# A change to a kernel

A Trainium2 kernel in Tile for eight cores. Each change is traced through the code before it is run; then its result is given, and at the end why.

## The inputs

From the reference program:

~~~python
D_MODEL = 1024
BATCH = 1
SEQ = 1024
DEPTH = 2
CHUNK = 64
N_MIXERS = 2
N_MLSTM = (DEPTH + 1) // 2
N_DIFF = DEPTH // 2
M_HEADS = 4
M_DK = D_MODEL // M_HEADS
M_DV = D_MODEL // M_HEADS
M_CONV = 4
M_IN_COLS = 2 * M_HEADS * M_DK + 2 * M_HEADS * M_DV + 2 * M_HEADS
D_HEADS = 8
D_HD = D_MODEL // (2 * D_HEADS)
D_VD = 2 * D_HD
D_IN_COLS = 3 * D_HEADS * D_VD
Q_BLOCK = 128
REL_BUCKETS = 32
REL_MAX_DIST = 128
D_FF = 2816
FFN_CONV = 3
LN_EPS = 1e-5
DEEPNORM_ALPHA = (2.0 * DEPTH) ** 0.25
DEEPNORM_BETA = (8.0 * DEPTH) ** -0.25
kernel_name = "hybrid_mlstm_diffattn_convffn_trunk"
_drawn_inputs = setup_float32
def setup_float32(seed: int = 0) -> dict:
    key = jax.random.key(0)
    ks = jax.random.split(key, 24)
    f32 = jnp.float32
    nrm = lambda k, shape, s: jax.random.normal(k, shape, f32) * s
    D = D_MODEL
    b_i = nrm(ks[7], (N_MLSTM, M_HEADS), 0.1)
    b_f = jnp.linspace(3.0, 6.0, M_HEADS, dtype=f32)[None, :] + nrm(ks[8], (N_MLSTM, M_HEADS), 0.1)
    return {
        "x": nrm(ks[0], (BATCH, SEQ, D), 1.0),
        "c": nrm(ks[1], (BATCH, D), 1.0),
        "w_ada": nrm(ks[2], (DEPTH, D, 6 * D), 0.1 * D ** -0.5),
        "b_ada": nrm(ks[3], (DEPTH, 6 * D), 0.02),
        "ln_g": 1.0 + nrm(ks[4], (DEPTH, 2, D), 0.02),
        "ln_b": nrm(ks[5], (DEPTH, 2, D), 0.02),
        "m_w_in": nrm(ks[6], (N_MLSTM, D, M_IN_COLS), D ** -0.5),
        "m_b_gate": jnp.concatenate([b_i, b_f], axis=-1),
        "m_conv_w": nrm(ks[9], (N_MLSTM, M_CONV, 2 * M_HEADS * M_DK), M_CONV ** -0.5),
        "m_conv_b": nrm(ks[10], (N_MLSTM, 2 * M_HEADS * M_DK), 0.02),
        "m_norm_g": 1.0 + nrm(ks[11], (N_MLSTM, M_HEADS * M_DV), 0.02),
        "m_w_out": nrm(ks[12], (N_MLSTM, M_HEADS * M_DV, D), DEEPNORM_BETA * (M_HEADS * M_DV) ** -0.5),
        "d_w_in": nrm(ks[13], (N_DIFF, D, D_IN_COLS), D ** -0.5),
        "d_lambda": nrm(ks[14], (N_DIFF, 4, D_HD), 0.1),
        "d_norm_g": 1.0 + nrm(ks[15], (N_DIFF, D_HEADS * D_VD), 0.02),
        "d_w_out": nrm(ks[16], (N_DIFF, D_HEADS * D_VD, D), DEEPNORM_BETA * (D_HEADS * D_VD) ** -0.5),
        "rel_bias": nrm(ks[17], (REL_BUCKETS, D_HEADS), 0.3),
        "f_w_up": nrm(ks[18], (DEPTH, D, 2 * D_FF), D ** -0.5),
        "f_conv_w": nrm(ks[19], (DEPTH, FFN_CONV, 2 * D_FF), FFN_CONV ** -0.5),
        "f_conv_b": nrm(ks[20], (DEPTH, 2 * D_FF), 0.02),
        "f_w_down": nrm(ks[21], (DEPTH, D_FF, D), DEEPNORM_BETA * D_FF ** -0.5),
    }
def setup_float32(seed=0):
    import zlib
    import numpy as np
    out = dict(_drawn_inputs(seed))
    spreads = {}
    factors = {'m_conv_b': 8.0, 'm_norm_g': 8.0, 'd_norm_g': 8.0, 'f_conv_b': 5.935}
    for name, (base, spread) in spreads.items():
        noise = np.random.default_rng([zlib.crc32(name.encode()), seed]).standard_normal(out[name].shape)
        drawn = base * np.exp(spread * noise) if base else spread * noise
        out[name] = __import__('jax').numpy.asarray(drawn.astype(out[name].dtype))
    for name, factor in factors.items():
        out[name] = (out[name] * factor).astype(out[name].dtype)
    return out
def setup_inputs():
    return {k: jnp.asarray(v).astype(jnp.bfloat16) for k, v in setup_float32(0).items()}
~~~

## The kernel

This version passes the check below. Parts that the changes do not touch are left out, as marked.

~~~python
import math
from contextlib import ExitStack
import numpy as np
import concourse.bass as bass
# ... lines 5 to 10 stand in the diff
ALPHA = 4.0 ** 0.25
LINIT = 0.8 - 0.6 * math.exp(-0.3)
EPS = 1e-5
NEG = -1e30
G8 = [list(range(8))]
# ... lines 16 to 35 left out
    oh[15] -= 1.0
    return oh
def _trineg():
    tri = np.where(np.arange(128)[:, None] > np.arange(128)[None, :], NEG, 0.0)
# ... lines 40 to 50 stand in the diff
            pass
def kernel(tc, ins, outs):
    nc = tc.nc
    out = outs[0]
    SP, PE, DVE, SC, PL = nc.sync, nc.tensor, nc.vector, nc.scalar, nc.gpsimd
    pid = nc.partition_id()
    head = pid // 2
    half = pid % 2
    rpar = (pid // 2) % 2
    order = {mybir.EngineType.PE, mybir.EngineType.Pool, mybir.EngineType.SP}
    with ExitStack() as es:
        cst = es.enter_context(tc.tile_pool(name="cst", bufs=1))
        wk = es.enter_context(tc.tile_pool(name="wk", bufs=2))
        rg = es.enter_context(tc.tile_pool(name="rg", bufs=1))
        pp = es.enter_context(tc.tile_pool(name="pp", bufs=1, space=bass.MemoryType.PSUM))
# ... lines 66 to 76 stand in the diff
            return rg.tile(shape, dt, name=name, offset=off)
        oh_d = nc.inline_tensor(_onehots(), name="relonehot")
        id_d = nc.inline_tensor(np.eye(128, dtype=np.float32), name="ident")
        pm = np.zeros((128, 128), np.float32)
# ... lines 81 to 87 left out
        sel_d = nc.inline_tensor(sel, name="parity")
        idb = cst.tile([128, 128], BF, name="idb")
        idf = cst.tile([128, 128], F32, name="idf")
        pmean = cst.tile([128, 128], F32, name="pmean")
        mk = cst.tile([128, 2, 128], F32, name="mk")
        self_ = cst.tile([1, 2, 128], F32, name="self")
        selb = cst.tile([1, 2, 128], BF, name="selb")
# ... lines 95 to 99 left out
        xt = [at(2048 * tb, [128, D], BF, f"x{tb}") for tb in range(8)]
        cT = cst.tile([128, 8], BF, name="cT")
        bA = cst.tile([128, 2], BF, name="bA")
        w0 = ins["m_w_in"][0]
        def wcols(start, n):
            return w0[:, bass.ds(start, n)].rearrange("(k p) n -> p k n", p=128)
        SP.dma_start(out=cT[:], in_=ins["c"][0, :].rearrange("(k p) -> p k", p=128))
# ... lines 107 to 112 stand in the diff
        wkT = at(63488, [128, 8, 256], BF, "wk")
        wv = at(67584, [128, 8, 258], BF, "wv")
        wo = at(71712, [128, 8, 256], BF, "wo")
        SP.dma_start(out=wv[:, :, 0:256], in_=wcols(2048 + head * 256, 256))
        for g in range(2):
            SP.dma_start(out=wv[:, :, 256 + g:257 + g], in_=wcols(4096 + 4 * g + head, 1))
        bg = cst.tile([128, 2, 1], BF, name="bg")
        SP.dma_start(out=bg[:], in_=ins["m_b_gate"][0].rearrange("(g h) -> g h", h=4)[:, bass.ds(head, 1)].partition_broadcast(128))
        SP.dma_start(out=wkT[:], in_=wcols(1024 + head * 256, 256))
        DVE.memset(pM[:], 0.0)
        SP.dma_start(out=pM[0:8, :], in_=ins["m_conv_w"][0].rearrange("j (s f) -> j s f", s=2)[:, :, bass.ds(head * 256, 256)])
        SP.dma_start(out=pM[8:10, :], in_=ins["m_conv_b"][0].rearrange("(s f) -> s f", s=2)[:, bass.ds(head * 256, 256)])
# ... lines 125 to 131 stand in the diff
        SP.dma_start(out=wo[:], in_=wcols(3072 + head * 256, 256))
        SP.dma_start(out=pA[0:4, :], in_=ins["b_ada"][0, bass.ds(pid * 512 + 2048, 512)].rearrange("(k p) -> k p", p=128))
        SP.dma_start(out=pA[4:10, :], in_=ins["b_ada"][1, bass.ds(pid * 768, 768)].rearrange("(k p) -> k p", p=128))
        SP.dma_start(out=pC[0:32, :], in_=ins["ln_g"].rearrange("l j (k p) -> (l j k) p", p=128))
        SP.dma_start(out=pC[32:64, :], in_=ins["ln_b"].rearrange("l j (k p) -> (l j k) p", p=128))
        wa2 = at(20480, [128, 8, 512], BF, "wa2")
        wa3 = at(28672, [128, 8, 768], BF, "wa3")
        SP.dma_start(out=wa2[:], in_=ins["w_ada"][0][:, bass.ds(pid * 512 + 2048, 512)].rearrange("(k p) n -> p k n", p=128))
        SP.dma_start(out=wa3[:], in_=ins["w_ada"][1][:, bass.ds(pid * 768, 768)].rearrange("(k p) n -> p k n", p=128))
        SP.dma_start(out=pmean[:], in_=pm_d[:])
        SP.dma_start(out=pF[0:12, :], in_=ins["f_conv_w"].rearrange("l j (s f) -> (l j) s f", s=2)[:, :, bass.ds(pid * 352, 352)])
        SP.dma_start(out=pF[12:16, :], in_=ins["f_conv_b"].rearrange("l (s f) -> (l s) f", s=2)[:, bass.ds(pid * 352, 352)])
        xres = []
        for X in range(2):
# ... lines 146 to 161 left out
        def load_wdn(l):
            wdn[l] = at(0, [128, 8, 3, D], BF, f"wdn{l}")
            for R in range(8):
# ... lines 165 to 167 left out
                ):
                    d = SP.dma_start(out=dst, in_=src)
                    tc.add_manual_dep(d.ins, last[0].name, mybir.DependencyInfo(mybir.DependencyClass.Sync, mybir.DependencyReason.DATA), reason="paced load")
                yield
        def load_ln(l, j):
            r = []
            for nm in ("ln_g", "ln_b"):
                t = cst.tile([128, 512], BF, name=nm, tag=nm, bufs=2)
                for hf in range(2):
                    SP.dma_start(out=t[hf * 64:hf * 64 + 64, :], in_=ins[nm][l, j, hf * 512:hf * 512 + 512].partition_broadcast(64))
                r.append(t)
            return r
        load_wout(0)
        load_wup(0)
        lnp0 = load_ln(0, 0)
# ... lines 183 to 190 stand in the diff
        PL.memset(one[:], 1.0)
        epsc = cst.tile([128, 2], F32, name="epsc")
        PL.memset(epsc[:], 0.0)
        PL.memset(epsc[:, 1:2], EPS)
        uT0 = at(75808, [128, 8, 1027], BF, "uT0")
        PL.memset(uT0[:, :, 0:3], 0.0)
# ... lines 197 to 199 left out
        def open_coll(outs_, n):
            state["g"] = tc.collective(replica_groups=G8, shared_outs=[t[:] for t in outs_], sems=n)
            state["cc"] = state["g"].__enter__()
            state["sems"] = list(state["cc"].sems)
        def close_coll():
            state["g"].__exit__(None, None, None)
        def send(dst, src, **pat):
            sm = state["sems"].pop(0)
            n = state["cc"].remote_dma_broadcast_einops(dst, src, remote_sem=sm, **pat)
            state["cc"].wait_inc(sm, n, acquire=[dst])
# ... lines 210 to 228 left out
        def xT(X):
            for k in range(8):
                p = mm(512, BF)
                for tb in range(4):
                    PE.transpose(p[:, tb * 128:tb * 128 + 128], xt[4 * X + tb][:, k * 128:k * 128 + 128], idb[:])
                o = uT0[:, k, 3 + X * 512:515 + X * 512]
                if k % 2:
                    SC.activation(o, p[:], ACT.Identity, bias=adaA[:, k:k + 1], scale=s0[:, k:k + 1])
                else:
                    DVE.tensor_scalar(o, p[:], s0[:, k:k + 1], adaA[:, k:k + 1], OP.mult, OP.add)
                yield
            for i in range(2):
                DVE.tensor_copy(uq[X][:, :, i, :], uT0[:, :, bass.ds(half * 128 + (X * 512 + i * 256), 131)])
# ... lines 242 to 260 left out
        def ada_rest():
# ... lines 262 to 276 left out
            coef = []
# ... lines 278 to 284 left out
            gates = []
            for i, g in enumerate((aL0[:, 0:8], aL0[:, 24:32], aL1[:, 16:24], aL1[:, 40:48])):
# ... lines 287 to 289 left out
                DVE.tensor_tensor(lo[:], g, hi[:], OP.subtract)
                gates.append((hi, lo))
            return coef, gates
        def gate_tile(hi, lo):
            p = mm()
            for k in range(8):
                o = p[(k // 4) * 64:(k // 4) * 64 + 64, (k % 4) * 128:(k % 4) * 128 + 128]
                for i, v in enumerate((hi, lo)):
                    PE.matmul(o, lhsT=v[:, k:k + 1].to_broadcast([128, 64]), rhs=idb[:], start=i == 0, stop=i == 1, skip_group_check=True)
# ... lines 299 to 304 stand in the diff
                    try:
                        next(g)
                    except StopIteration:
                        return
                yield
        def layer_norm(*a, **kw):
            return urgent(layer_norm_(*a, **kw))
        def layer_norm_(ybox, X, G1, lnp, coef, dst, final=False):
# ... lines 313 to 316 left out
            st = wk.tile([128, 6], F32, name="st", tag="st")
            DVE.bn_stats(st[:], z[:])
            mv = wk.tile([128, 2], F32, name="mv", tag="mv")
            DVE.bn_aggr(mv[:], st[:])
            DVE.scalar_tensor_tensor(mv[:, 1:2], mv[:, 0:1], mv[:, 0:1], mv[:, 1:2], OP.mult, OP.add)
            yield
            p = smt([128, 2])
            PE.matmul(p[:], lhsT=pmean[:], rhs=epsc[:], start=True, stop=False)
            PE.matmul(p[:], lhsT=pmean[:], rhs=mv[:], start=False, stop=True)
# ... lines 326 to 333 stand in the diff
                DVE.tensor_scalar(xh[:], z[:], ms[:, 0:1], ms[:, 3:4], OP.subtract, OP.mult)
                yield
                p = tpt()
                for c in range(4):
                    PE.transpose(p[:, c], xh[:, c * 128:(c + 1) * 128], idb[:])
                uo = wk.tile([128, 8, 64], BF, name="uo", tag="uo")
                cS, cB = coef
# ... lines 341 to 349 left out
            if final:
                DVE.tensor_tensor(xh[:], zf[:], lnp[1][:], OP.add)
                send(dst[:], xh[:], repeat="R p f -> S p R f")
            else:
                nx = cst.tile([128, 512], F32, name=f"xr{X}", tag=f"xr{X}")
                DVE.tensor_tensor(nx[:], zf[:], lnp[1][:], OP.add)
                xres[X] = nx
            yield
        def out_proj(l, X, lhs, ybox):
            y = mm()
# ... lines 360 to 366 stand in the diff
        for l in range(2):
            PL.memset(fhal[l][:], 0.0)
        def ffn_up(l, X, ug, hid):
            for b, (f0, n) in enumerate(FB):
                ys = []
                for s in range(2):
                    p = mm()
                    for k in range(8):
                        last[0] = PE.matmul(p[0:n, :], lhsT=wup[l][:, k, s * 352 + f0:s * 352 + f0 + n], rhs=ug[X][:, :, k, :], start=k == 0, stop=k == 7).ins
# ... lines 376 to 386 left out
                    if s == 1:
                        ge = f512()
                        SC.activation(ge[0:n, :], ys[1][0:n, :], ACT.Gelu)
                        act = wk.tile([128, 512], BF, name="act", tag="act", bufs=3)
                        DVE.tensor_tensor(act[0:n, :], ge[0:n, :], ys[0][0:n, :], OP.mult)
                        send(hid[X][b][:], act[0:n, :], rearrange="R p (S t) -> S p R t")
                    yield
        def ffn_down(l, X, hid, ybox):
            y = mm()
            for b, (_, n) in enumerate(FB):
# ... lines 397 to 403 stand in the diff
        qT = at(104736, [128, 2, 512], BF, "qT")
        V = at(106784, [128, 8, 257], BF, "V")
        P0 = [at(110912, [128, 4, 256], BF, "P0a"), at(112960, [128, 8, 256], BF, "P0b")]
        tho = [at(117056 + 1024 * X, [128, 2, 256], BF, f"tho{X}") for X in range(2)]
        nMb = [at(119104 + 1024 * X, [128, 256], F32, f"nMb{X}") for X in range(2)]
        nMd = [at(121152 + 2048 * X, [128, 2, 2, 128], F32, f"nMd{X}") for X in range(2)]
        rnM = at(125248, [1, 512], BF, "rnM")
        num = [at(126272 + 2080 * X, [128, 2, 257], F32, f"num{X}") for X in range(2)]
        rB = at(53248, [1, 512], F32, "rB")
        ra = at(55296, [1, 512], F32, "ra")
        rM = at(57344, [1, 512], F32, "rM")
        rfl = at(51200, [1, 512], F32, "rfl")
# ... lines 416 to 418 left out
        acol = cst.tile([128, 8], F32, name="acol")
        flo = [cst.tile([128, 2], F32, name=f"flo{X}") for X in range(2)]
# ... lines 421 to 427 left out
        def proj0(X):
# ... lines 429 to 438 left out
            with tc.high_priority():
                f = gt[:, :, 1]
                sm = wk.tile([128, 8], F32, name="smg", tag="smg")
# ... lines 442 to 461 left out
            def qblk(b):
                p = mm(262)
                for k in range(8):
                    last[0] = PE.matmul(p[:], lhsT=wqT[:, k, b * 128:b * 128 + 128], rhs=uq[X][:, k, :, :].rearrange("p i t -> p (i t)"), start=k == 0, stop=k == 7).ins
                w = [mpar(2 * j, b) for j in range(4)]
                xs = wk.tile([128, 2, 131], BF, name="qxs", tag="qxs")
                p3 = p[:].rearrange("p (i t) -> p i t", t=131)
                SC.copy(xs[:], p3)
                y = f512((128, 2, 128))
                SC.activation(y[:], p3[:, :, 3:131], ACT.Identity, bias=mpar(8, b), scale=w[3])
# ... lines 472 to 481 stand in the diff
                DVE.tensor_tensor_scan(rB[:], ones, row[0][:], carry[0], OP.mult, OP.add)
                DVE.tensor_tensor(ra[:], row[1][:], rB[:], OP.subtract)
                DVE.tensor_tensor_scan(rM[:], ones, ra[:], carry[1], OP.mult, OP.max)
                if X == 0:
                    DVE.tensor_copy(cr[:, 0:1], rB[:, 511:512])
                    DVE.tensor_copy(cr[:, 1:2], rM[:, 511:512])
# ... lines 488 to 519 stand in the diff
                p = mm(256)
# ... lines 521 to 526 stand in the diff
            for m in range(2 * X + 2):
                i0 = 1 if m == 2 * X + 1 else 0
                w = 256 - 128 * i0
                p = mm().rearrange("p (s n) -> p s n", s=2)
                W = wk.tile([128, 2, 256], BF, name="W", tag="W")
                for s in range(2):
                    sb = 2 * m + s
                    for b in range(2):
                        last[0] = PE.matmul(p[:, s, 0:w], lhsT=kT[:, b, sb * 128:sb * 128 + 128], rhs=qT[:, b, X * 256 + 256 - w:X * 256 + 256], start=b == 0, stop=b == 1).ins
                    a = acol[:, sb:sb + 1]
                    if m < 2 * X:
                        SC.activation(W[:, s, :], nMb[X][:], ACT.Exp, bias=a)
                    elif i0 == 0:
                        SC.activation(W[:, s, 0:128], nMd[X][:, 0, s], ACT.Exp, bias=a)
                        SC.activation(W[:, s, 128:256], nMb[X][:, 128:256], ACT.Exp, bias=a)
                    else:
                        SC.activation(W[:, s, 0:128], nMd[X][:, 1, s], ACT.Exp, bias=a)
                DVE.tensor_tensor(P0[X][:, 2 * m:2 * m + 2, 256 - w:256], p[:, :, 0:w], W[:, :, 0:w], OP.mult)
                yield
        def av0(X, hrecv):
            ssq = wk.tile([128, 4], F32, name="ssq", tag="ssq")
            for i in range(2):
                p = mm(257)
                n = 4 * X + 2 * i + 2
                for s in range(n):
                    last[0] = PE.matmul(p[:], lhsT=P0[X][:, s, i * 128:i * 128 + 128], rhs=V[:, s, :], start=s == 0, stop=s == n - 1).ins
                DVE.tensor_copy(num[X][:, i], p[:])
                jk = wk.tile([128, 256], BF, name="jk", tag="jk", bufs=1)
                SC.activation(jk[:], p[:, 0:256], ACT.Square, accum_out=ssq[:, i:i + 1])
                yield
            den = num[X][:, :, 256]
# ... lines 558 to 568 stand in the diff
            yield
            p = tpt()
            for b in range(2):
                for i in range(2):
                    PE.transpose(p[:, b * 2 + i], hs[:, i, b * 128:b * 128 + 128], idb[:])
            hT = wk.tile([128, 2, 2, 2, 2, 64], BF, name="hT0", tag="hT")
            for b in range(2):
                src = p[:, 2 * b:2 * b + 2].rearrange("p i (h t) -> p i h t", t=64)
                for jj in range(2):
                    if jj:
                        SC.activation(hT[:, :, jj, :, b], src, ACT.Copy, scale=mpar(10, b))
                    else:
                        DVE.tensor_scalar(hT[:, :, jj, :, b], src, mpar(10, b), None, OP.mult)
            send(hrecv[:], hT[:].rearrange("p i j h b t -> p (i j h b t)"), rearrange="R p (S f) -> S p R f")
# ... lines 583 to 629 stand in the diff
        tab = cst.tile([32, 1], BF, name="tab")
        SP.dma_start(out=tab[:], in_=ins["rel_bias"][:, bass.ds(pid, 1)])
        ohf = f512((32, 383))
        SP.dma_start(out=ohf[:], in_=oh_d[:])
        dl = wk.tile([128, 4, 64], BF, name="dl", tag="xh")
        SP.dma_start(out=dl[:], in_=ins["d_lambda"][0].partition_broadcast(128))
        def prep1():
            ohb = wk.tile([32, 383], BF, name="ohb", tag="fxs", bufs=3)
            DVE.tensor_copy(ohb[:], ohf[:])
            p = mm(383)
            PE.matmul(p[:], lhsT=tab[:].to_broadcast([32, 128]), rhs=ohb[:], start=True, stop=True)
            r = f512((128, 383))
            DVE.tensor_copy(r[:], p[:])
            sk = dr.tile([128 * 383], F32, name="skew")
            SP.dma_start(out=sk[:].rearrange("(p n) -> p n", n=383), in_=r[:])
            t = f512((128, 256))
            SP.dma_start(out=t[:], in_=sk[127:127 + 128 * 382].rearrange("(p n) -> p n", n=382)[:, 0:256])
            DVE.memset(t[0:64, 192:256], NEG)
            hi = cst.tile([128, 256], BF, name="dbias")
            DVE.tensor_copy(hi[:], t[:])
            lq = f512((128, 2, 64))
            DVE.tensor_tensor(lq[:], dl[:, 0:4:2], dl[:, 1:4:2], OP.mult)
            ls = cst.tile([128, 2], F32, name="ls")
            DVE.tensor_reduce(out=ls[:], in_=lq[:], op=OP.add, axis=AXX)
            SC.activation(ls[:], ls[:], ACT.Exp)
            nlam = cst.tile([128, 1], F32, name="nlam")
# ... lines 656 to 671 stand in the diff
            for blk in range(2):
                p = mm()
                for k in range(8):
                    last[0] = PE.matmul(p[:], lhsT=win1[:, k, blk * 128:blk * 128 + 128], rhs=u[:, k, :], start=k == 0, stop=k == 7).ins
                if blk == 0:
                    for c in range(2):
                        r = slice(c * 64, c * 64 + 64)
                        SC.activation(qz[r, c, t0:t0 + 512], p[r, :], ACT.Copy, scale=0.125)
                else:
                    SC.copy(kT1[:, t0:t0 + 512], p[:])
                yield
            p = mm()
            for tb in range(4):
                for k in range(8):
                    last[0] = PE.matmul(p[:, tb * 128:tb * 128 + 128], lhsT=u[:, k, tb * 128:tb * 128 + 128], rhs=win1[:, k, 256:384], start=k == 0, stop=k == 7, skip_group_check=True).ins
                if tb % 2:
                    yield
            SC.copy(V1[:, 4 * X:4 * X + 4, :], p[:].rearrange("p (a b) -> p a b", b=128))
        def attn1(X, hrecv):
            ssq = wk.tile([128, 4], F32, name="ssq", tag="ssq")
            rcp = {}
            def logits(g):
                kmax = (g + 1) * 128
# ... lines 695 to 698 left out
                sm = wk.tile([128, 2, 2], F32, name="sms", tag="sms", bufs=3)
                for c in range(2):
                    lhs = qz[:, c, g * 128:g * 128 + 128]
# ... lines 702 to 714 left out
                    else:
                        DVE.tensor_scalar(nm[:, c:c + 1], mx[:, c, 0:1], -1.0, None, OP.mult)
                    for i, (p, n0, n1) in enumerate(ps):
                        SC.activation(Pc[g % 2][:, c, n0:n1], p[:, 0:n1 - n0], ACT.Exp, bias=nm[:, c:c + 1], accum_out=sm[:, c, i:i + 1])
                s = wk.tile([128, 2], F32, name="s2", tag="s2", bufs=3)
                if nch == 2:
                    DVE.tensor_reduce(out=s[:], in_=sm[:], op=OP.add, axis=AXX)
                else:
                    DVE.tensor_copy(s[:], sm[:, :, 0])
# ... lines 724 to 730 stand in the diff
                for q in range(g // 4 + 1):
# ... lines 732 to 738 stand in the diff
                        DVE.tensor_copy(PTt[g % 2][:, 4:4 + n], p[:, 0:n])
                p = mm(128)
                for kb in range(g + 1):
                    last[0] = PE.matmul(p[:], lhsT=PTt[g % 2][:, kb], rhs=V1[:, kb, :], start=kb == 0, stop=kb == g).ins
                DVE.tensor_scalar(oo[X][:, tb], p[:], rcp[g][:, 0:1], None, OP.mult)
# ... lines 744 to 819 stand in the diff
~~~

## The check

Each version is built for the chip and then run in the instruction-level simulator with its race detector on. The run must end, and the outputs must be finite and agree with the reference within bounds. A version can fail by a data race, a semaphore race, a deadlock, NaN or inf, wrong values, a read of memory that it has not written, or a refusal by the build. The simulator fills memory that was never written with NaN and refuses most reads of bytes that still belong to an earlier tile. Tile gives a tile its slot at its first write; tiles of one tag take their slots in the order in which the code first writes them, while other ready work may be reordered; a deadlock over slots is found when the kernel is built.

## Change 1, to the kernel above

~~~diff
--- before.py
+++ after.py
@@ -5,6 +5,7 @@
 from concourse import mybir
 BF = mybir.dt.bfloat16
 F32 = mybir.dt.float32
+I32 = mybir.dt.int32
 ACT = mybir.ActivationFunctionType
 OP = mybir.AluOpType
 AXX = mybir.AxisListType.X
@@ -40,11 +41,6 @@
     mk = np.zeros((2, 128, 2, 128), np.float32)
     mk[0, :, 0], mk[0, :, 1], mk[1, :, 1] = tri, NEG, tri
     return mk
-def weave(main, side, every=1, after=0):
-    for i, _ in enumerate(main):
-        if i >= after and (i - after) % every == every - 1:
-            next(side, None)
-    run(side)
 def run(*gens):
     for g in gens:
         for _ in g:
@@ -66,11 +62,11 @@
         dr = es.enter_context(tc.tile_pool(name="dr", bufs=1, space=bass.MemoryType.DRAM))
         es.enter_context(tc.manual_schedule(engines=order))
         def mm(w=512, dt=F32):
-            return pp.tile([128, w], dt, name="mm", tag="mm", bufs=5)
+            return pp.tile([128, w], dt, name="mm", tag="mm", bufs=6)
         def tpt():
             return pp.tile([128, 4, 128], BF, name="tp", tag="tp", bufs=2)
         def smt(shape):
-            return pp.tile(shape, F32, name="sm", tag="sm")
+            return pp.tile(shape, F32, name="sm", tag="tp", bufs=2)
         def f512(shape=(128, 512)):
             return wk.tile(list(shape), F32, name="f", tag="f", bufs=6)
         def at(off, shape, dt, name):
@@ -107,6 +103,7 @@
         SC.dma_start(out=idf[:], in_=id_d[:])
         SP.dma_start(out=wa1[:], in_=ins["w_ada"][0][:, bass.ds(pid * 256, 256)].rearrange("(k p) n -> p k n", p=128))
         SC.dma_start(out=bA[:], in_=ins["b_ada"][0, bass.ds(pid * 256, 256)].rearrange("(k p) -> p k", p=128))
+        SC.dma_start(out=self_[:], in_=sel_d[bass.ds(half, 1)])
         for tb in range(4):
             SP.dma_start(out=xt[tb][:], in_=ins["x"][0, tb * 128:(tb + 1) * 128, :])
         wqT = at(59392, [128, 8, 256], BF, "wq")
@@ -125,7 +122,6 @@
         SP.dma_start(out=pM[10:11, :], in_=ins["m_norm_g"][0:1, bass.ds(head * 256, 256)])
         SP.dma_start(out=pM[11:12, 0:128], in_=ins["d_norm_g"][0:1, bass.ds(pid * 128, 128)])
         SP.dma_start(out=wqT[:], in_=wcols(head * 256, 256))
-        SP.dma_start(out=self_[:], in_=sel_d[bass.ds(half, 1)])
         SP.dma_start(out=mk[:], in_=mk_d[bass.ds(half, 1)].rearrange("o p j n -> (o p) j n"))
         for tb in range(4, 8):
             SP.dma_start(out=xt[tb][:], in_=ins["x"][0, tb * 128:(tb + 1) * 128, :])
@@ -183,8 +179,6 @@
         lnp1 = load_ln(0, 1)
         last = [None]
         DVE.tensor_copy(idb[:], idf[:])
-        mhalf = cst.tile([128, 4], F32, name="mhalf")
-        PL.memset(mhalf[:], -0.5)
         ln64 = cst.tile([128, 1], F32, name="ln64")
         PL.memset(ln64[:], math.log(64.0))
         one = cst.tile([1, 1], F32, name="one")
@@ -299,6 +293,19 @@
             t = cst.tile([128, 512], F32, name="G1", tag="G1", bufs=2)
             SC.activation(t[:], p[:], ACT.Copy, bias=1.0)
             return t
+        def rsqrt(y, h, n):
+            i = wk.tile([128, 4], I32, name="nwi", tag="nwi")
+            t = wk.tile([128, 4], F32, name="nwt", tag="nwt")
+            i, t = i[:, 0:n], t[:, 0:n]
+            DVE.tensor_scalar(i, h.bitcast(I32), 1, None, OP.logical_shift_right)
+            DVE.tensor_scalar(y.bitcast(I32), i, -1.0, float(0x5EF759DF), OP.mult, OP.add)
+            for _ in range(2):
+                if n == 1:
+                    DVE.scalar_tensor_tensor(t, y, y, h, OP.mult, OP.mult)
+                else:
+                    DVE.tensor_tensor(t, y, y, OP.mult)
+                    DVE.tensor_tensor(t, t, h, OP.mult)
+                DVE.scalar_tensor_tensor(y, t, 1.5, y, OP.subtract, OP.mult)
         def urgent(g):
             while True:
                 with tc.high_priority():
@@ -326,8 +333,8 @@
             ms = wk.tile([128, 4], F32, name="ms", tag="ms")
             DVE.tensor_copy(ms[:, 0:2], p[:])
             DVE.scalar_tensor_tensor(ms[:, 2:3], ms[:, 0:1], ms[:, 0:1], ms[:, 1:2], OP.mult, OP.subtract)
-            DVE.tensor_scalar(ms[:, 2:3], ms[:, 2:3], -1.0, EPS, OP.mult, OP.max)
-            PL.tensor_tensor(ms[:, 3:4], ms[:, 2:3], mhalf[:, 0:1], OP.pow)
+            DVE.tensor_scalar(ms[:, 2:3], ms[:, 2:3], -0.5, 0.5 * EPS, OP.mult, OP.max)
+            rsqrt(ms[:, 3:4], ms[:, 2:3], 1)
             xh = wk.tile([128, 512], BF, name="xh", tag="xh")
             zf = f512()
             if not final:
@@ -360,7 +367,7 @@
             for k in range(8):
                 for hf in range(2):
                     last[0] = PE.matmul(y[hf * 64:hf * 64 + 64, :], lhsT=lhs(k), rhs=wout[l][:, k, hf * 512:hf * 512 + 512], start=k == 0, stop=k == 7, skip_group_check=True).ins
-                if k % 4 == 3:
+                if k == 3:
                     yield
             ybox.append(y)
         fhal = [cst.tile([128, 6, 2], BF, name=f"fhal{l}") for l in range(2)]
@@ -397,7 +404,7 @@
                 for R in range(8):
                     for hf in range(2):
                         last[0] = PE.matmul(y[hf * 64:hf * 64 + 64, :], lhsT=hid[X][b][:, R], rhs=wdn[l][0:n, R, b, hf * 512:hf * 512 + 512], start=b + R == 0, stop=b == 2 and R == 7, skip_group_check=True).ins
-                    if R % 4 == 3:
+                    if R % 4 == 3 and b * 8 + R < 23:
                         yield
             ybox.append(y)
         kT = at(100640, [128, 2, 1024], BF, "kT")
@@ -472,10 +479,34 @@
                 for j in range(3):
                     DVE.scalar_tensor_tensor(y[:], xs[:, :, j:j + 128], w[j], y[:], OP.mult, OP.add)
                 silu2(qT[:, b, X * 256:X * 256 + 256], y[:].rearrange("p i t -> p (i t)"), 256)
+            def place_gates():
+                with tc.high_priority():
+                    mp = mm(256)
+                    for i in range(2):
+                        for jj in range(2):
+                            c0 = (2 * i + jj) * 128
+                            PE.matmul(mp[:, i * 128:i * 128 + 128], lhsT=selb[0:1, jj, :], rhs=rnM[:, c0:c0 + 128], start=jj == 0, stop=jj == 1, skip_group_check=True)
+                    SC.copy(nMb[X][:], mp[:])
+                    DVE.tensor_tensor(
+                        nMd[X][:],
+                        mp[:].rearrange("p (i t) -> p i t", t=128).unsqueeze(2).to_broadcast([128, 2, 2, 128]),
+                        mk[:].unsqueeze(1).to_broadcast([128, 2, 2, 128]),
+                        OP.add,
+                    )
+                    cp = smt([128, 8])
+                    for tb in range(4):
+                        PE.transpose(cp[:, tb:tb + 1], ra[:, tb * 128:tb * 128 + 128], idf[0:1, 0:1])
+                    for i in range(2):
+                        for jj in range(2):
+                            c0 = (2 * i + jj) * 128
+                            PE.matmul(cp[:, 4 + i:5 + i], lhsT=rfl[:, c0:c0 + 128], rhs=self_[0:1, jj, 0:1], start=jj == 0, stop=jj == 1, skip_group_check=True)
+                    DVE.tensor_copy(acol[:, X * 4:X * 4 + 4], cp[:, 0:4])
+                    SC.activation(flo[X][:], cp[:, 4:6], ACT.Exp, bias=ln64[:])
             kblk(0)
             yield
+            qblk(0)
             with tc.high_priority():
-                row = [pp.tile([1, 512], F32, name="mm", tag="mm", bufs=5) for _ in range(2)]
+                row = [pp.tile([1, 512], F32, name="mm", tag="mm", bufs=6) for _ in range(2)]
                 for i in range(2):
                     for tb in range(4):
                         PE.transpose(row[i][:, tb * 128:tb * 128 + 128], sm[:, i * 4 + tb:i * 4 + tb + 1], idf[:])
@@ -488,32 +519,9 @@
                     carry[0], carry[1] = cr[:, 0:1], cr[:, 1:2]
                 DVE.tensor_scalar(rnM[:], rM[:], -1.0, None, OP.mult)
                 DVE.tensor_tensor(rfl[:], rnM[:], rB[:], OP.subtract)
-            qblk(0)
             yield
             kblk(1)
             yield
-            with tc.high_priority():
-                mp = mm(256)
-                for i in range(2):
-                    for jj in range(2):
-                        c0 = (2 * i + jj) * 128
-                        PE.matmul(mp[:, i * 128:i * 128 + 128], lhsT=selb[0:1, jj, :], rhs=rnM[:, c0:c0 + 128], start=jj == 0, stop=jj == 1, skip_group_check=True)
-                SC.copy(nMb[X][:], mp[:])
-                DVE.tensor_tensor(
-                    nMd[X][:],
-                    mp[:].rearrange("p (i t) -> p i t", t=128).unsqueeze(2).to_broadcast([128, 2, 2, 128]),
-                    mk[:].unsqueeze(1).to_broadcast([128, 2, 2, 128]),
-                    OP.add,
-                )
-                cp = smt([128, 8])
-                for tb in range(4):
-                    PE.transpose(cp[:, tb:tb + 1], ra[:, tb * 128:tb * 128 + 128], idf[0:1, 0:1])
-                for i in range(2):
-                    for jj in range(2):
-                        c0 = (2 * i + jj) * 128
-                        PE.matmul(cp[:, 4 + i:5 + i], lhsT=rfl[:, c0:c0 + 128], rhs=self_[0:1, jj, 0:1], start=jj == 0, stop=jj == 1, skip_group_check=True)
-                DVE.tensor_copy(acol[:, X * 4:X * 4 + 4], cp[:, 0:4])
-                SC.activation(flo[X][:], cp[:, 4:6], ACT.Exp, bias=ln64[:])
             qblk(1)
             yield
             for i in range(2):
@@ -521,6 +529,8 @@
                 for k in range(8):
                     last[0] = PE.matmul(p[:], lhsT=uq[X][:, k, i, 3:131], rhs=wo[:, k, :], start=k == 0, stop=k == 7).ins
                 SC.activation(tho[X][:, i, :], p[:], ACT.Tanh, scale=0.5)
+                if i == 0:
+                    place_gates()
                 yield
             DVE.tensor_scalar(tho[X][:], tho[X][:], 1.0, None, OP.add)
         def scores0(X):
@@ -558,11 +568,11 @@
             dd = wk.tile([128, 2], F32, name="dd", tag="dd")
             DVE.scalar_tensor_tensor(dd[:], den, -1.0, den, OP.mult, OP.max)
             DVE.tensor_tensor(dd[:], dd[:], flo[X][:], OP.max)
-            DVE.scalar_tensor_tensor(dd[:], dd[:], EPS, dd[:], OP.mult, OP.mult)
-            DVE.tensor_scalar(ssq[:, 0:2], ssq[:, 0:2], 1.0 / 256, 1e-36, OP.mult, OP.max)
+            DVE.scalar_tensor_tensor(dd[:], dd[:], 0.5 * EPS, dd[:], OP.mult, OP.mult)
+            DVE.tensor_scalar(ssq[:, 0:2], ssq[:, 0:2], 0.5 / 256, 1e-36, OP.mult, OP.max)
             DVE.tensor_tensor(dd[:], dd[:], ssq[:, 0:2], OP.add)
             rs = wk.tile([128, 4], F32, name="rs", tag="rs")
-            PL.tensor_tensor(rs[:, 0:2], dd[:], mhalf[:, 0:2], OP.pow)
+            rsqrt(rs[:, 0:2], dd[:], 2)
             hs = wk.tile([128, 2, 256], BF, name="hs0", tag="uo")
             for i in range(2):
                 DVE.scalar_tensor_tensor(hs[:, i], num[X][:, i, 0:256], rs[:, i:i + 1], tho[X][:, i], OP.mult, OP.mult)
@@ -583,47 +593,50 @@
             yield
         def take_h0(hrecv):
             t = wk.tile([128, 4, 128], BF, name="hsel", tag="hsel")
-            DVE.tensor_copy(t[:], hrecv[:].rearrange("p (h j) f -> p h j f", j=2)[:, :, bass.ds(rpar, 1), :].rearrange("p h j f -> p h (j f)"))
+            PL.tensor_copy(t[:], hrecv[:].rearrange("p (h j) f -> p h j f", j=2)[:, :, bass.ds(rpar, 1), :].rearrange("p h j f -> p h (j f)"))
             return lambda k: t[:, k // 2, (k % 2) * 64:(k % 2) * 64 + 64]
         params()
         DVE.tensor_scalar(pBs[:, 10:23:12], pBs[:, 10:23:12], 0.5, None, OP.mult)
-        weave(proj0(0), xT(1))
+        def chain(*gens):
+            for g in gens:
+                yield from g
+        def sched(main, plan):
+            for i, _ in enumerate(main):
+                for g in plan.get(i, ()):
+                    if callable(g):
+                        g()
+                    else:
+                        next(g, None)
+        xb = xT(1)
+        sched(proj0(0), {i: (xb,) for i in range(10)})
         coef, gates = ada_rest()
         fparams()
         close_coll()
         hrA = at(49152, [128, 8, 128], BF, "hrA")
         open_coll([hrA], 1)
-        pB_ = proj0(1)
-        def both(*gens):
-            live = list(gens)
-            while live:
-                for g in list(live):
-                    if next(g, live) is live:
-                        live.remove(g)
-                yield
-        def early_a():
-            yield from scores0(0)
-            yield from urgent(av0(0, hrA))
+        box = {}
+        def mk_g(n, i):
+            def f():
+                box[n] = gate_tile(*gates[i])
+            return f
         paced = load_wdn(0)
-        weave(pB_, both(early_a(), paced))
+        scA, avA = scores0(0), urgent(av0(0, hrA))
+        sched(proj0(1), {0: (paced,), 1: (paced, scA), 2: (paced, scA), 3: (paced,), 4: (avA,), 5: (paced, avA), 6: (mk_g("G1", 0),), 7: (avA,), 8: (paced,), 9: (paced,)})
+        run(avA)
         close_coll()
         hrB = at(51200, [128, 8, 128], BF, "hrB")
         ug = [at(59392 + 8192 * X, [128, 8, 8, 64], BF, f"ug0{X}") for X in range(2)]
         hid = [[at(53248 + 1024 * (3 * X + b), [n, 8, 64], BF, f"hid0{X}{b}") for b, (_, n) in enumerate(FB)] for X in range(2)]
         u1 = [at(75808 + 8192 * X, [128, 8, 512], BF, f"u1{X}") for X in range(2)]
         open_coll([hrB, *ug, *hid[0], *hid[1], *u1], 11)
-        def second(*gens):
-            for g in gens:
-                yield from g
-        yA, yB = [], []
-        with tc.high_priority():
-            lhs = take_h0(hrA)
-        G1 = gate_tile(*gates[0])
-        run(out_proj(0, 0, lhs, yA))
-        lnA = layer_norm(yA, 0, G1, lnp0, coef[0], ug[0])
-        weave(second(scores0(1), urgent(av0(1, hrB))), lnA, 1)
-        G2 = gate_tile(*gates[1])
-        run(paced)
+        def oproj_ln(l, X, lhs_, G, lnp, cf, dst):
+            y = []
+            yield from out_proj(l, X, lhs_(), y)
+            yield from layer_norm(y, X, G, lnp, cf, dst)
+        def down_ln(l, X, hid_, G, lnp, cf, dst, final=False):
+            y = []
+            yield from ffn_down(l, X, hid_, y)
+            yield from layer_norm(y, X, G, lnp, cf, dst, final)
         win1 = at(92256, [128, 8, 384], BF, "win1")
         for s in range(3):
             SP.dma_start(out=win1[:, :, s * 128:s * 128 + 128], in_=ins["d_w_in"][0][:, bass.ds(pid * 128 + s * 1024, 128)].rearrange("(k p) n -> p k n", p=128))
@@ -656,16 +669,13 @@
             DVE.tensor_tensor(nlam[:], ls[:, 1:2], ls[:, 0:1], OP.subtract)
             DVE.tensor_scalar(nlam[:], nlam[:], -LINIT, None, OP.add)
             return hi, nlam
-        dbias, nlam = prep1()
         qz = at(98400, [128, 2, 1024], BF, "qz")
-        PL.memset(qz[:], 0.0)
         kT1 = at(102496, [128, 1024], BF, "kT1")
         V1 = at(104544, [128, 8, 128], BF, "V1")
         Pc = [at(106592 + 4096 * i, [128, 2, 1024], BF, f"Pc{i}") for i in range(2)]
-        pd = [at(114784 + 2048 * i, [128, 1024], BF, f"pd{i}") for i in range(2)]
+        pd = [at(o, [128, 1024], BF, f"pd{i}") for i, o in enumerate((114784, 116832, 127072))]
         PTt = [at(118880 + 2048 * i, [128, 8, 128], BF, f"PTt{i}") for i in range(2)]
         oo = [at(122976 + 2048 * X, [128, 4, 128], F32, f"oo{X}") for X in range(2)]
-        hs1 = [at(127072 + 1024 * X, [128, 4, 128], BF, f"hs1{X}") for X in range(2)]
         def proj1(X):
             t0 = X * 512
             u = u1[X]
@@ -724,7 +734,7 @@
                 r = wk.tile([128, 4], F32, name="rcp", tag="rcp", bufs=3)
                 DVE.reciprocal(r[:, 0:2], s[:])
                 DVE.scalar_tensor_tensor(r[:, 2:3], s[:, 0:1], nlam[:], r[:, 1:2], OP.mult, OP.mult)
-                DVE.scalar_tensor_tensor(pd[g % 2][:, 0:kmax], Pc[g % 2][:, 1, 0:kmax], r[:, 2:3], Pc[g % 2][:, 0, 0:kmax], OP.mult, OP.add)
+                DVE.scalar_tensor_tensor(pd[g % 3][:, 0:kmax], Pc[g % 2][:, 1, 0:kmax], r[:, 2:3], Pc[g % 2][:, 0, 0:kmax], OP.mult, OP.add)
                 rcp[g] = r
             def values(g):
                 tb = g % 4
@@ -732,7 +742,7 @@
                     n = min(4, g + 1 - 4 * q)
                     p = tpt()
                     for i in range(n):
-                        PE.transpose(p[:, i], pd[g % 2][:, (4 * q + i) * 128:(4 * q + i + 1) * 128], idb[:])
+                        PE.transpose(p[:, i], pd[g % 3][:, (4 * q + i) * 128:(4 * q + i + 1) * 128], idb[:])
                     if q == 0:
                         SC.copy(PTt[g % 2][:, 0:n], p[:, 0:n])
                     else:
@@ -744,76 +754,93 @@
                 jk = wk.tile([128, 256], BF, name="jk", tag="jk", bufs=1)
                 SC.activation(jk[:, 0:128], oo[X][:, tb], ACT.Square, accum_out=ssq[:, tb:tb + 1])
             g0 = 4 * X
+            logits(g0)
+            yield
+            logits(g0 + 1)
+            yield
+            for tb in range(2, 4):
+                logits(g0 + tb)
+                yield
+                values(g0 + tb - 2)
+                yield
+            values(g0 + 2)
+            yield
+            values(g0 + 3)
+            DVE.tensor_scalar(ssq[:], ssq[:], 0.5 / 128, 0.5 * EPS, OP.mult, OP.add)
+            rs = wk.tile([128, 4], F32, name="rs", tag="rs")
+            rsqrt(rs[:], ssq[:], 4)
+            hs = wk.tile([128, 4, 128], BF, name="hs1", tag="uo")
             for tb in range(4):
-                logits(g0 + tb)
-                yield
-                if tb:
-                    values(g0 + tb - 1)
-                    yield
-            values(g0 + 3)
-            DVE.tensor_scalar(ssq[:], ssq[:], 1.0 / 128, EPS, OP.mult, OP.add)
-            rs = wk.tile([128, 4], F32, name="rs", tag="rs")
-            PL.tensor_tensor(rs[:], ssq[:], mhalf[:], OP.pow)
-            for tb in range(4):
-                DVE.tensor_scalar(hs1[X][:, tb], oo[X][:, tb], rs[:, tb:tb + 1], None, OP.mult)
+                DVE.tensor_scalar(hs[:, tb], oo[X][:, tb], rs[:, tb:tb + 1], None, OP.mult)
             yield
             p = tpt()
             for tb in range(4):
-                PE.transpose(p[:, tb], hs1[X][:, tb], idb[:])
+                PE.transpose(p[:, tb], hs[:, tb], idb[:])
             hT = wk.tile([128, 512], BF, name="hT1", tag="hT")
             DVE.tensor_scalar(hT[:], p[:].rearrange("p a b -> p (a b)"), mpar(11, 0), 1.0 - LINIT, OP.mult, OP.mult)
             send(hrecv[:], hT[:], rearrange="R p (S t) -> S p R t")
             yield
-        with tc.high_priority():
-            lhs = take_h0(hrB)
-        def down_b(l, hid_, X, G, lnp, cf, dst, final=False):
-            y = []
-            yield from ffn_down(l, X, hid_, y)
-            yield from layer_norm(y, X, G, lnp, cf, dst, final)
-        def oproj_ln(l, X, lhs_, G, lnp, cf, dst):
-            y = []
-            yield from out_proj(l, X, lhs_, y)
-            yield from layer_norm(y, X, G, lnp, cf, dst)
-        weave(ffn_up(0, 0, ug, hid), oproj_ln(0, 1, lhs, G1, lnp0, coef[0], ug[1]), 1, after=1)
+        def do_prep():
+            box["p"] = prep1()
+        lnA = oproj_ln(0, 0, lambda: take_h0(hrA), box["G1"], lnp0, coef[0], ug[0])
+        avB = urgent(av0(1, hrB))
+        sched(chain(scores0(1), avB), {1: (lnA,), 2: (lnA, paced), 3: (), 4: (lnA,), 5: (lnA, mk_g("G2", 1), do_prep)})
+        run(lnA)
+        run(paced)
+        dbias, nlam = box["p"]
+        PL.memset(qz[:], 0.0)
+        lnB = oproj_ln(0, 1, lambda: take_h0(hrB), box["G1"], lnp0, coef[0], ug[1])
+        dA = down_ln(0, 0, hid, box["G2"], lnp1, coef[1], u1[0])
+        sched(ffn_up(0, 0, ug, hid), {2: (lnB,), 3: (lnB,), 5: (lnB,)})
         load_wout(1)
         lnp2 = load_ln(1, 0)
-        y = []
-        run(ffn_down(0, 0, hid, y))
-        weave(ffn_up(0, 1, ug, hid), layer_norm(y, 0, G2, lnp1, coef[1], u1[0]), 1, after=0)
+        next(dA)
+        run(lnB)
+        for _ in range(5):
+            next(dA)
+        sched(ffn_up(0, 1, ug, hid), {1: (dA,), 2: (dA,)})
+        run(dA)
         load_wup(1)
-        G3 = gate_tile(*gates[2])
-        y = []
-        run(ffn_down(0, 1, hid, y))
-        lnB = layer_norm(y, 1, G2, lnp1, coef[1], u1[1])
-        weave(proj1(0), lnB)
-        lnp3 = load_ln(1, 1)
-        close_coll()
+        mk_g("G3", 2)()
+        lnp3 = None
+        dB = down_ln(0, 1, hid, box["G2"], lnp1, coef[1], u1[1])
+        run(proj1(0))
+        for _ in range(6):
+            next(dB)
         hr = [at(49152 + 1024 * X, [128, 8, 64], BF, f"hr1{X}") for X in range(2)]
         hid = [[at(53248 + 1024 * (3 * X + b), [n, 8, 64], BF, f"hid1{X}{b}") for b, (_, n) in enumerate(FB)] for X in range(2)]
         ug = [at(59392 + 8192 * X, [128, 8, 8, 64], BF, f"ug1{X}") for X in range(2)]
-        open_coll([*hr, *ug, *hid[0], *hid[1]], 10)
+        gth = [at(75808 + 8192 * X, [128, 8, 512], BF, f"gth{X}") for X in range(2)]
+        def swap():
+            close_coll()
+            open_coll([hr[0]], 1)
+        atA = attn1(0, hr[0])
         paced = load_wdn(1)
-        weave(attn1(0, hr[0]), paced, 2)
-        run(proj1(1))
-        G4 = gate_tile(*gates[3])
-        weave(attn1(1, hr[1]), oproj_ln(1, 0, lambda k: hr[0][:, k], G3, lnp2, coef[2], ug[0]), 1, after=1)
-        weave(ffn_up(1, 0, ug, hid), oproj_ln(1, 1, lambda k: hr[1][:, k], G3, lnp2, coef[2], ug[1]), 1, after=1)
-        y = []
-        run(ffn_down(1, 0, hid, y))
-        gth = [at(75808 + 8192 * X, [128, 8, 512], BF, f"gth{X}") for X in range(2)]
+        sched(atA, {1: (dB,), 3: (dB, dB, swap), 4: (paced,), 5: (paced,), 6: (paced,)})
+        lnp3 = load_ln(1, 1)
+        sched(proj1(1), {0: (paced,), 1: (mk_g("G4", 3),), 2: (paced,)})
+        close_coll()
+        open_coll([hr[1], *ug, *hid[0], *hid[1], *gth], 11)
+        lnA = oproj_ln(1, 0, lambda: lambda k: hr[0][:, k], box["G3"], lnp2, coef[2], ug[0])
+        upA = ffn_up(1, 0, ug, hid)
+        sched(attn1(1, hr[1]), {0: (lnA,), 1: (lnA,), 2: (paced,), 3: (lnA,), 4: (lnA, paced), 5: (lnA, paced), 6: (), 7: (upA,)})
+        run(paced)
+        lnB = oproj_ln(1, 1, lambda: lambda k: hr[1][:, k], box["G3"], lnp2, coef[2], ug[1])
+        dA = down_ln(1, 0, hid, box["G4"], lnp3, None, gth[0], True)
+        sched(upA, {1: (lnB,), 2: (lnB,), 4: (lnB,)})
+        next(dA)
+        run(lnB)
+        for _ in range(5):
+            next(dA)
         def store(X):
             for hf in range(2):
                 (SP if hf else SC).dma_start(
                     out=out[0, X * 512:X * 512 + 512, hf * 512:hf * 512 + 512].rearrange("(r t) f -> t r f", t=64),
                     in_=gth[X][hf * 64:hf * 64 + 64, :, :],
                 )
-        run(ffn_up(1, 1, ug, hid))
-        close_coll()
-        open_coll(gth, 2)
-        run(layer_norm(y, 0, G4, lnp3, None, gth[0], final=True))
-        y = []
-        run(ffn_down(1, 1, hid, y))
+        sched(ffn_up(1, 1, ug, hid), {1: (dA,)})
+        run(dA)
+        run(down_ln(1, 1, hid, box["G4"], lnp3, None, gth[1], True))
         store(0)
-        run(layer_norm(y, 1, G4, lnp3, None, gth[1], final=True))
         store(1)
         close_coll()
~~~

### Trace

1. The hunks, in order.
 - `I32` is added. `weave` is removed.
 - PSUM tag `mm` goes from 5 to 6 slots, and `smt` moves from tag `sm` to tag `tp` (2 slots).
 - The `self_` load moves from SP to the SC queue. `mhalf` goes.
 - `rsqrt` is added, with tags `nwi` and `nwt`, and replaces three Pool `pow` calls (layer norm, `av0`, `attn1`).
 - `out_proj` and `ffn_down` lose their last yield.
 - `place_gates` is factored out and called in the `tho` loop at `i == 0`. `qblk(0)` precedes `row`.
 - `take_h0` moves to Pool.
 - The driver is rewritten with `sched`, and `prep1` and the `qz` memset move.
 - `pd` has three buffers, the third where `hs1` stood. `hs` uses tag `uo`. `attn1` runs logits two blocks ahead.
 - The tail has new collectives: `[hr[0]]` with 1 semaphore, then `hr[1]`, `ug`, `hid`, `gth` with 11.

2. PSUM banks. Before: mm 5 + tp 2 + sm 1 = 8. After: 6 + 2 = 8, and the PSUM page of the Trainium skill gives 8 banks per partition. `row` also says `bufs=6`. A `tp` tile is 1 KiB and `sm` smaller; both fit one bank.

3. Can `tp` sharing lock up? PE runs in code order. In `layer_norm_` the `smt` tile is emptied by `DVE.tensor_copy(ms[:, 0:2], p[:])` before `tpt()` is filled. In `place_gates`, `cp` is emptied by the `acol` copy and the `flo` Exp. None of these readers needs a later PE instruction, so no cycle arises.

4. `rsqrt` arithmetic. Layer norm: `ms[:, 2:3]` is mean² − E − EPS = −(var + EPS), since the `epsc` matmul adds EPS to E; times −0.5, max 0.5·EPS, gives h = v/2 with v = var + EPS. The usual constant 0x5F3759DF applies to v. Halving lowers the bits by 0x00800000, the shift halves that to 0x00400000, and 0x5F3759DF − 0x00400000 = 0x5EF759DF, as written. The shift is on raw int32 bits. The second op runs in fp32, where integers near 1e9 round by at most some tens of units, negligible against a 2^23 mantissa.
 Newton: t = y²h, y ← (t − 1.5)y, which is the negative of the usual step. Two trips flip the sign twice, so y ends positive. Error goes from about 3.4% to 0.2% to about 5e-6. Closed by `for _ in range(2)`.

5. Other callers. `av0`: `0.5 * EPS` on dd² and `0.5 / 256` on ssq both halve v; the floor 1e-36 gives y near 1e18 and y² near 1e36, still finite. `attn1`: `0.5 / 128, 0.5 * EPS` halves v. With n = 2 or 4 the two-tensor branch is used, because a pointer scalar is one column. All operands are SBUF, fp32 or int32, and start at partition 0, so the quadrant warning on VectorE inputs does not bite. Same-engine read-after-write is ordered by Tile's dependencies.

6. `xT(1)` has no closing `run`. It has 8 k yields, then the `uq` copies: nine nexts needed. `proj0` shows six yields; lines 429–438 and 442–461 are left out. The plans name indices 0 to 9, consistent with ten yields, but the printed lines do not settle it.

7. `place_gates` order. `proj0(0)` calls it before its fifth printed yield, so `acol[0:4]`, `nMb[0]`, `nMd[0]` and `flo[0]` are written before `scores0(0)` in `proj0(1)`. `rnM`, `ra` and `rfl` are overwritten for X = 1 only afterwards. `hrB` at 51200 and `hid` at 53248, over `rfl`, `rB`, `ra`, `rM`, open after `proj0(1)` ends.

8. First-layer interleaving. `scA` gets two nexts, enough for m = 0 and 1, so `P0[0]` is filled before `avA` at index 4. `avA` is completed by `run(avA)` and sends `hrA` before `close_coll()`. `wdn[0]`, bytes 0–49152, overlies `xt`, `wa2` and `wa3`; their readers `xT` and `ada_rest` are issued earlier, given step 6.

9. Can `take_h0` on the in-order Pool block a send that peers need? `hrA` is sent before `lnA` starts. `chain(scores0(1), avB)` is consumed whole, so `hrB` is sent before `lnB` makes its first `take_h0(hrB)`. The operand is SBUF only, legal for GpSimd; its reader is PE across engines, ordered by Tile. No cycle.

10. Moved prep. `dl` holds one of two `xh` slots until `do_prep` at index 5. `lnA` takes only one `xh` before that, and `lnB` starts later. `ohf` holds one of six `f` slots. `win1` follows `proj0(1)`. `qz` at 98400–102496 overlaps `kT` at 100640, but its memset stands after the scores chain.

11. `lnp2 = load_ln(1, 0)` is issued before `run(lnB)`, while tag `ln_b` has two slots and `lnB` still reads `lnp[1]` of `lnp0`. Does in-order SP deadlock? `ffn_up` yields six times; `lnB` has had three nexts and stopped after `xh`. SP waits for the later `DVE.tensor_tensor(nx[:], ...)`. That read needs only `z`, `ms` and `lnp`; the PE transposes traced before it stand behind the first `ffn_down` matmuls, which need `wdn[0]` (`run(paced)` earlier) and `hid[0]` (sent within `ffn_up`, earlier). Nothing printed there waits on an SP instruction behind `lnp2`. SP stalls, then continues.

12. G1 slots, two: G3 follows `run(lnB)`, the last G1 reader; G4 follows `dB`'s sixth next, in which it last reads G2. Each `box[...]` key is set before it is read, `G1` given at least seven yields in `proj0`. `lnp3` also follows `dB`.

13. `swap`. The 11 semaphores are hrB 1 + ug 2 + hid 6 + u1 2. `dB`: `ffn_down` yields five times, so the sixth next reaches the norm's first yield. Index 1 reaches the second; the two at index 3 reach the last yield and the end, with slack of one for lines 341–349. So `u1[1]` is sent before `close_coll()`. `attn1` yields nine times and sends only after index 7, so `hr[0]` uses the new collective's semaphore.

14. Last collective: 1 + 2 + 3 + 3 + 2 = 11 semaphores. `gth` at 75808 overlies `u1`, whose last reader `proj1(1)` is issued earlier. `ug` and `hid` overlie tiles whose readers, `ffn_up(0,1)` and `dB`, are also done. Sends: ug[0], hr[1], six hid, ug[1], two gth = 11.

15. `attn1` lookahead. Order is L0 L1 L2 V0 L3 V1 V2 V3. `rcp` has 3 slots: three live at L2, V0 frees one before L3. `pd[g % 3]`: L3 reuses pd[0] after V0. pd[2] at 127072–129120 sits over `num`, long dead, and ends where `hs1` ended. `upA` at index 7 needs `ug[0]`, sent by `lnA` by its next at index 4 or 5.

16. End. `dA` reaches the final send during `ffn_up(1, 1)`, then `run(dA)`. `down_ln(1, 1, ...)` sends `gth[1]`. Both stores follow their sends, before `close_coll()`.

17. Weighing. No printed line gives a fault. The riskiest new access is the early `lnp2` load in step 11, closed by `lnB`'s remaining reads not depending on later SP work. The yield count in step 6 is unprinted, and the builder's view of int32 arithmetic in `rsqrt` is the other residue. Forecast: the version passes.

Verdict before the run: it passes the check (chance of passing: 82 in 100).

### Result

The version passed the check.

## Why change 1 passed

A near version deadlocked:

~~~text
concourse.bass_interp.DeadlockException: Deadlock detected!
Tile qz_1021 (needed by I-1022, InstMemset from kernel.py::673) is waiting for a slot of tag 'offset=98400 bytes=4096 bufs=1 align_bytes=32' of pool 'rg' (bufs=1); live tiles on the bytes of that tag's free slots: kT_309.
If tiles on the same bytes must be live at the same time, give one of them other bytes, for example with offset= or a larger ring window.
Core 0, ins I-1054, InstTensorCopy from kernel.py::596 deadlocked waiting for instruction I-1022, InstMemset from kernel.py::673 to start in instruction I-1054
[cut]
~~~

From that version to this one (the hunks that bear on the fault; 3 others are left out):

~~~diff
--- before.py
+++ after.py
@@ -671,12 +671,10 @@
             return hi, nlam
         qz = at(98400, [128, 2, 1024], BF, "qz")
-        PL.memset(qz[:], 0.0)
         kT1 = at(102496, [128, 1024], BF, "kT1")
         V1 = at(104544, [128, 8, 128], BF, "V1")
         Pc = [at(106592 + 4096 * i, [128, 2, 1024], BF, f"Pc{i}") for i in range(2)]
-        pd = [at(114784 + 2048 * i, [128, 1024], BF, f"pd{i}") for i in range(2)]
+        pd = [at(o, [128, 1024], BF, f"pd{i}") for i, o in enumerate((114784, 116832, 127072))]
         PTt = [at(118880 + 2048 * i, [128, 8, 128], BF, f"PTt{i}") for i in range(2)]
         oo = [at(122976 + 2048 * X, [128, 4, 128], F32, f"oo{X}") for X in range(2)]
-        hs1 = [at(127072 + 1024 * X, [128, 4, 128], BF, f"hs1{X}") for X in range(2)]
         def proj1(X):
             t0 = X * 512
@@ -790,4 +789,5 @@
         run(paced)
         dbias, nlam = box["p"]
+        PL.memset(qz[:], 0.0)
         lnB = oproj_ln(0, 1, lambda: take_h0(hrB), box["G1"], lnp0, coef[0], ug[1])
         dA = down_ln(0, 0, hid, box["G2"], lnp1, coef[1], u1[0])
~~~

The easiest place to break was the `qz` clear. `qz` takes bytes 98400 to 102496, and `kT` takes 100640 to 104736, so the two share bytes. `kT` is live until `scores0(1)` has issued its last matmuls. Pool is in `order`, so it runs in code order, and `take_h0` now puts `PL.tensor_copy` on that queue.

In the near version `PL.memset(qz[:], 0.0)` stands right after `qz = at(...)`, before the `sched` of `chain(scores0(1), avB)`. The message shows the clear, I-1022, waiting for the bytes of live tile `kT_309`, and the Pool copy I-1054 of `take_h0` waiting for I-1022 to start. The likely rest of the cycle is that PE's later score matmuls, which alone release `kT`, stand behind the `out_proj` matmuls of `lnA`, which read that copy's tile.

The passing version places the clear after `run(paced)` and `dbias, nlam = box["p"]`. By then every `kT` read is issued, and none depends on a later Pool instruction. The rule, from the message, is that a tile's first write waits for live tiles on its bytes. The `pd` and `hs` edits between the two versions play no part in that message.

On a chip. No chip run of this version is shown, and a pass in the simulator leaves that open.

The trace in hindsight. Step 10 decided it: it named the overlap and the memset's place after the scores chain. Step 9's "No cycle" covered only the sends and not the `qz` wait; it holds for this version because of step 10.

Step 17 ranked the wrong access: "The riskiest new access is the early `lnp2` load"; the near version's deadlock lies in the `qz` memset.

Step 13 is right in "`attn1` yields nine times": the printed generator yields 1 + 1 + 4 + 1 + 1 + 1 = 9 times, and its claim that the send comes after index 7 stands too.

Step 17, in that ranking, went wrong. Step 6 rested on left-out lines of `proj0`, step 13 partly on those of `layer_norm_`. The pass settles both for the simulator, and the int32 doubt.

To carry over. When a clear on an in-order queue targets a fixed offset, list the live tiles on those bytes and check that none of their remaining reads depends on a later instruction of that same queue, especially after new work has been moved onto the queue.
